# A change to a kernel

A Trainium2 kernel in raw Bass. Each change is traced through the code before it is run; then its result is given, and at the end why.

## The inputs

From the reference program:

~~~python
D_MODEL = 1024
BATCH = 1
SEQ = 512
DEPTH = 2
GRID_W = 64
CTX_LEN = 256
N_MIXERS = 2
N_HEADS = 16
HEAD_DIM = D_MODEL // N_HEADS
WIN_ROWS = 8
WIN_COLS = 16
CONV_WIDTH = 3
MLP_MULT = 4
D_FF = MLP_MULT * D_MODEL
N_CONV_LAYERS = (DEPTH + 1) // 2
N_ATTN_LAYERS = DEPTH // 2
RMS_EPS = 1e-6
NEG_INF = -1e30
ATTN_SCALE = HEAD_DIM ** -0.5
kernel_name = "hybrid_conv_natten_dit_block"
_drawn_inputs = setup_inputs
def setup_inputs(seed: int = 0) -> dict:
    key = jax.random.key(seed)
    ks = jax.random.split(key, 17)
    D = D_MODEL
    def nrm(k, shape, s):
        return jax.random.normal(k, shape, jnp.float32) * s
    return {
        "x": nrm(ks[0], (BATCH, SEQ, D), 1.0),
        "c": nrm(ks[1], (BATCH, D), 1.0),
        "ctx": nrm(ks[2], (BATCH, CTX_LEN, D), 1.0),
        "c_ctx": nrm(ks[3], (D,), 1.0),
        "norm1_g": 1.0 + nrm(ks[4], (DEPTH, D), 0.02),
        "norm2_g": 1.0 + nrm(ks[5], (DEPTH, D), 0.02),
        "ada_w": nrm(ks[6], (DEPTH, D, 6 * D), D ** -0.5),
        "ada_b": nrm(ks[7], (DEPTH, 6 * D), 0.01),
        "conv_in_w": nrm(ks[8], (N_CONV_LAYERS, D, 3 * D), D ** -0.5),
        "conv_w": nrm(ks[9], (N_CONV_LAYERS, CONV_WIDTH, D), CONV_WIDTH ** -0.5),
        "conv_out_w": nrm(ks[10], (N_CONV_LAYERS, D, D), D ** -0.5),
        "attn_qkv_w": nrm(ks[11], (N_ATTN_LAYERS, D, 3 * D), D ** -0.5),
        "attn_rpb": nrm(ks[12], (N_ATTN_LAYERS, N_HEADS, 2 * WIN_ROWS - 1, 2 * WIN_COLS - 1), 0.1),
        "attn_out_w": nrm(ks[13], (N_ATTN_LAYERS, D, D), D ** -0.5),
        "mlp_w1": nrm(ks[14], (DEPTH, D, D_FF), D ** -0.5),
        "mlp_w2": nrm(ks[15], (DEPTH, D_FF, D), D_FF ** -0.5),
        "final_g": 1.0 + nrm(ks[16], (D,), 0.02),
    }
def setup_inputs(seed=0):
    import zlib
    import numpy as np
    out = dict(_drawn_inputs(seed))
    spreads = {}
    factors = {'norm2_g': 3.351, 'attn_rpb': 64.0, 'final_g': 23.506, 'ctx': 64.0, 'c_ctx': 8.0}
    for name, (base, spread) in spreads.items():
        noise = np.random.default_rng([zlib.crc32(name.encode()), seed]).standard_normal(out[name].shape)
        drawn = base * np.exp(spread * noise) if base else spread * noise
        out[name] = __import__('jax').numpy.asarray(drawn.astype(out[name].dtype))
    for name, factor in factors.items():
        out[name] = (out[name] * factor).astype(out[name].dtype)
    return out
~~~

## The kernel

This version passes the check below. Parts that the changes do not touch are left out, as marked.

~~~python
from contextlib import ExitStack
import numpy as np
import concourse.bass as bass
from concourse import mybir
F32 = mybir.dt.float32
F32R = mybir.dt.float32r
ALU = mybir.AluOpType
ACT = mybir.ActivationFunctionType
AX_X = mybir.AxisListType.X
P = 128
D = 1024
KT = D // P
LAT, CTX = 512, 256
TOK = LAT + CTX
ROWS, COLS = 8, 64
# ... lines 16 to 18 left out
CHUNKS = F // D
EPS = 1e-6
MASKED = -1e30
LOWEST = -3.0e38
ATTN_SCALE = DH ** -0.5
# ... lines 24 to 26 left out
U_ATTN = U_MLP[0] + 2 * KT * CHUNKS
U_ATTN_OUT = U_ATTN + 3 * KT
U_MLP[1] = U_ATTN_OUT + KT
UNITS = U_MLP[1] + 2 * KT * CHUNKS
PRO = KT
WIDTH = [24, 32, 32, 24]
KEYS = [[(0, 64), (128, 256)], [(128, 384)], [(256, 512)], [(384, 512), (64, 128)]]
KEY_TILES = [
    [(0, 0, 64, 0), (1, 0, 128, 64)],
    [(1, 0, 128, 0), (2, 0, 128, 128)],
    [(2, 0, 128, 0), (3, 0, 128, 128)],
    [(3, 0, 128, 0), (0, 64, 128, 64)],
# ... lines 39 to 45 stand in the diff
def constants():
    ident = np.eye(P, dtype=np.float32)
# ... lines 48 to 56 left out
NCONST = 2 * P + 96
def free(view, dims):
    return bass.AP(view.tensor, view.offset, [list(view.ap[0])] + dims)
def build(nc, x, c, ctx, c_ctx, norm1_g, norm2_g, ada_w, ada_b, conv_in_w, conv_w, conv_out_w,
          attn_qkv_w, attn_rpb, attn_out_w, mlp_w1, mlp_w2, final_g, consts, out):
    base = (nc.sbuf_base + 63) // 64 * 64
    def at(name, shape, dt, word):
        assert base + 4 * (word + int(np.prod(shape[1:]))) <= nc.sbuf_usable_end, name
        return nc.alloc_sbuf_tensor_at(name, shape, dt, offset=base + 4 * word)
    o_x = 0
    o_h = o_x + KT * TOK
    o_g = o_h + 2 * KT * TOK
    o_s = o_g + 2 * KT * TOK
    o_wr = o_s + 6400
    o_ar = o_wr + 2 * KT * P
    o_wh = o_ar + 2 * KT * P
    o_wl = o_wh + 4 * KT * P
    o_acc = o_wl + 4 * KT * P
# ... lines 75 to 81 stand in the diff
    PRA = at("param_rows_a", [80, P], F32, o_h + KT * TOK)
    PRB = at("param_rows_b", [96, P], F32, o_h + KT * TOK + P)
# ... lines 84 to 86 left out
    GH_ = at("g_hi", [P, KT, TOK], F32R, o_g)
    GL_ = at("g_lo", [P, KT, TOK], F32R, o_g + KT * TOK)
    ADAF = at("ada_first", [P, KT, 2 * D], F32, o_g)
    OH = at("o_hi", [P, KT, LAT], F32R, o_g)
    OL = at("o_lo", [P, KT, LAT], F32R, o_g + KT * LAT)
    QH = at("q_hi", [P, 2, LAT], F32R, o_g + 2 * KT * LAT)
    QL = at("q_lo", [P, 2, LAT], F32R, o_g + 2 * KT * LAT + 2 * LAT)
    PTH = at("pt_hi", [P, 4, 2 * P], F32R, o_g + 2 * KT * LAT + 4 * LAT)
# ... lines 95 to 102 stand in the diff
    GF = at("conv_g", [P, 2, TOK], F32, o_s + 6 * TOK + 32)
    RR = at("relu", [P, 2, TOK], F32, o_s)
    AA = at("relu2", [P, 2, TOK], F32, o_s + 2 * TOK)
    T1 = at("normed", [P, 2, TOK], F32, o_s)
    HF = at("modulated", [P, 2, TOK], F32, o_s + 2 * TOK)
    AROW = at("ada_first_rows", [2, 4, 512], F32, o_s + 2 * TOK)
    SQ = at("squares", [P, 2, TOK], F32, o_s + 4096)
# ... lines 110 to 112 left out
    WH = at("w_hi", [P, 4, KT, P], F32R, o_wh)
    WL = at("w_lo", [P, 4, KT, P], F32R, o_wl)
    AC = at("ada_acc", [P, 2, 2, 512], F32, o_acc)
    DI = at("inv_diag", [P, TOK // P, P], F32, o_acc)
    EE = at("probs", [P, 2, 2, 512], F32, o_acc)
# ... lines 118 to 122 left out
    MSKR = at("window_masks", [P, 3, 32], F32R, w)
    w += 96
    ONES = at("ones", [P, P], F32, w)
    w += P
    PT_ = at("params", [P, 176], F32, w)
    w += 176
    ADA = at("ada", [P, 2, 2, 48], F32, w)
    w += 192
    AM = at("scale_terms", [P, 4, 2, KT], F32, w)
# ... lines 132 to 145 stand in the diff
    with ExitStack() as es:
        PS = es.enter_context(nc.psum_tensor("ps", [P, 4, 1024], F32))
        PSB = PS[:, :, :].rearrange("p s (b n) -> p (s b) n", b=2)
        def sem(name):
            return es.enter_context(nc.semaphore(name))
        x_in = [sem(f"x_in{t}") for t in range(TOK // P)]
        pa_in, pb_in, const_in, rpb_in, scratch_in = map(sem, ("pa_in", "pb_in", "const_in", "rpb_in", "scratch_in"))
# ... lines 153 to 159 stand in the diff
        hi_done, lo_done, units_done, act_evac, dve_evac = map(sem, (
            "hi_done", "lo_done", "units_done", "act_evac", "dve_evac"))
        ada_used, ada_red, ada_step, ada_set, am_set = map(sem, (
            "ada_used", "ada_red", "ada_step", "ada_set", "am_set"))
        sq_done, ss_done, ms_done, rms_done, rec_done, diag_done, inv_done = map(sem, (
# ... lines 165 to 171 stand in the diff
        y_out, yt_mm, row_done = map(sem, ("y_out", "yt_mm", "row_done"))
        block = es.enter_context(nc.Block())
# ... lines 174 to 176 left out
        def evac_counts(phase, i, s):
# ... lines 178 to 182 left out
            a, d = {"mlp0": (2 + KT, PRO + 3 * KT), "mlp1": (2 + KT + CHUNKS * KT, PRO + (4 + CHUNKS) * KT),
                    "attn_out": (2 + KT + CHUNKS * KT, PRO + (3 + CHUNKS) * KT)}[phase]
# ... lines 185 to 190 stand in the diff
        ADA_CONV = [[] for _ in range(12)]
        for b_, first in enumerate((0, 2, 5, 8)):
# ... lines 193 to 199 left out
        def _(sp):
# ... lines 201 to 210 left out
            def load(phase, i, s, src):
                u = unit_index(phase, i, s)
                sp.wait_ge(lo_done, u + 1)
                sp.dma_start(WR[:, s % 2, :, :], src).then_inc(w_in[s % 2], 16)
# ... lines 215 to 223 left out
            def mlp(layer, phase):
                w1 = mlp_w1[layer].rearrange("(k p) n -> p k n", p=P)
                w2 = mlp_w2[layer].rearrange("(k p) n -> p k n", p=P)
                with sp.Fori(0, CHUNKS) as i:
                    for s in range(KT):
                        load(phase, i, s, w1[:, :, bass.ds(i * D + s * P, P)])
                    for s in range(KT):
# ... lines 231 to 244 stand in the diff
            mlp(1, "mlp1")
            for k in range(KT):
                sp.wait_ge(row_done, k + 1)
                sp.dma_start(out[0].rearrange("(t p) n -> p t n", p=P)[:, :, k * P:(k + 1) * P],
                             OUTB[:, k, :, :]).then_inc(out_done, 16)
            sp.wait_ge(out_done, 16 * KT)
        @block.gpsimd
        def _(pool):
# ... lines 253 to 277 left out
                        n += 1
            with pool.Fori(0, 4) as i:
# ... lines 280 to 286 stand in the diff
        @block.tensor
        def _(pe):
            def unit_mms(slot, wslots, hi, lo, tok, ready=None):
                segs = SEG[tok]
                for k in range(KT):
                    for p_ in range(3):
                        wt, rt = ((WH, hi), (WL, hi), (WH, lo))[p_]
                        if ready and p_ != 1:
                            pe.wait_ge(ready[p_ // 2], ready[2] + k + 1)
                        for sl, ws in zip(slot, wslots):
                            for a, b in segs:
                                mm = pe.matmul(PS[:, sl, a:b], wt[:, ws, k, :], rt[:, k, a:b],
                                               start=(k == 0 and p_ == 0), stop=(k == KT - 1 and p_ == 2))
                            if k == KT - 1 and p_ == 2:
                                mm.then_inc(units_done, 1)
            def wait_unit(phase, i, s):
                u = unit_index(phase, i, s)
                pe.wait_ge(lo_done, u + 3)
# ... lines 305 to 322 left out
            def norm(n, tok):
                pe.wait_ge(ss_done, 6 * (n + 1))
                for sq in (SS, SQ[:, 1, :]):
                    if sq is not SS:
                        pe.wait_ge(sq_done, KT * (n + 1))
                    for g, (a, b) in enumerate(SEG[tok]):
                        for t in range(a // P, b // P):
                            mm = pe.matmul(PS[:, 2, g * 512 + t:g * 512 + t + 1], sq[:, t * P:(t + 1) * P], ONES[:, 0:1],
                                           start=(sq is SS and t == a // P), stop=(sq is not SS), skip_group_check=True)
                        if sq is not SS:
                            mm.then_inc(ms_done, 1)
# ... lines 334 to 394 left out
            def mlp(layer, phase, tok, norm_no):
                with pe.Fori(0, CHUNKS) as i:
                    for s in range(2 * KT):
# ... lines 398 to 406 left out
                        else:
# ... lines 408 to 414 left out
                            else:
                                unit_mms([s % 4], [s % 4], GH_, GL_, tok)
# ... lines 417 to 514 stand in the diff
            norm_inverse(3, LAT)
            mlp(1, "mlp1", LAT, 3)
            norm(4, LAT)
            norm_inverse(4, LAT)
            for k in range(KT):
# ... lines 520 to 522 left out
                for t in range(LAT // P):
                    mm = pe.transpose(PS[:, k % 2, t * P:(t + 1) * P], HF[:, k % 2, t * P:(t + 1) * P], IDN)
                mm.then_inc(yt_mm, 1)
        @block.scalar
        def _(act):
            for r, src in ((40, conv_w[0].rearrange("j (k p) -> (j k) p", p=P)),
                           (64, c.rearrange("b (k p) -> (b k) p", p=P)), (72, c_ctx.rearrange("(k p) -> k p", p=P))):
                act.dma_start(PRA[r:r + src.shape[0], :], src).then_inc(pa_in, 16)
            act.dma_start(CO[:, :], consts).then_inc(const_in, 16)
            for t in range(1, TOK // P, 2):
                src = x[0, t * P:(t + 1) * P, :] if t < 4 else ctx[0, (t - 4) * P:(t - 3) * P, :]
# ... lines 534 to 542 stand in the diff
                half = {"conv_in": i * 6, "conv_out": U_CONV_OUT // 2, "mlp0": U_MLP[0] // 2 + i * 8,
                        "attn": U_ATTN // 2 + i * 6, "attn_out": U_ATTN_OUT // 2,
                        "mlp1": U_MLP[1] // 2 + i * 8}[phase] + (s + 2) // 2
                split_hi((u, half), (s + 2) % 4)
            def squares(n, k, wait, tok):
# ... lines 548 to 550 left out
                dst = SS if k == 0 else SQ[:, k % 2, :]
# ... lines 552 to 560 left out
            def norm(n, tok, ada):
                if ada is not None:
                    act.wait_ge(am_set, 2 * (n + 1))
                for k in range(KT):
                    act.wait_ge(t1_done, n * KT + k + 1)
                    if ada is None:
                        if k >= 2:
                            act.wait_ge(yt_mm, k - 1)
                        act.activation(HF[:, k % 2, 0:LAT], T1[:, k % 2, 0:LAT], ACT.Copy,
                                       scale=PT_[:, 32 + k:33 + k]).then_inc(y_out, 1)
                        continue
                    layer, sh = ada
                    if k >= 2:
                        act.wait_ge(h_done, n * KT + k - 1)
                    for cond, (a, b) in enumerate(SEG[tok]):
                        ins = act.activation(HH[:, k, a:b], T1[:, k % 2, a:b], ACT.Identity,
                                             bias=ADA[:, layer, cond, sh + k:sh + k + 1], scale=AM[:, n, cond, k:k + 1])
                    ins.then_inc(h_hi, 1)
                    act.activation(HF[:, k % 2, 0:LAT], T1[:, k % 2, 0:LAT], ACT.Identity,
                                   bias=ADA[:, layer, 0, sh + k:sh + k + 1], scale=AM[:, n, 0, k:k + 1]).then_inc(hf_lat, 1)
# ... lines 581 to 619 left out
            def mlp(layer, phase, tok, norm_next):
                tiles = KT + layer * CHUNKS * KT
                def chunk(i, last):
                    for s in range(2 * KT):
                        if not (last and layer == 1 and s >= 2 * KT - 2):
                            split_ahead(phase, i, s)
                        if s < KT:
# ... lines 627 to 634 left out
                            act.activation(RR[:, s % 2, 0:tok], PS[:, s % 4, 0:tok], ACT.Relu).then_inc(act_evac, 1)
                            act.wait_ge(act_evac, evac_counts(phase, i, s + 1)[0])
                            act.activation(GH_[:, s, 0:tok], RR[:, s % 2, 0:tok], ACT.Square).then_inc(g_hi, 1)
                        elif last:
                            squares(norm_next, s - KT, (dve_evac, evac_counts(phase, i, s + 1)[1]), tok)
# ... lines 640 to 687 stand in the diff
            root(3, LAT)
# ... lines 689 to 693 left out
        def _(dve):
            def split_lo(u, slot):
# ... lines 696 to 701 stand in the diff
                if k == 0 or k == KT - 1:
# ... lines 703 to 706 left out
                dve.tensor_tensor(SS[:, 0:tok], SS[:, 0:tok], SQ[:, k % 2, 0:tok], ALU.add).then_inc(ss_done, 1)
            def norm(n, tok, ada, meanwhile=None):
# ... lines 709 to 780 left out
            def ada_out(slot, tile):
                for cond in range(2):
                    dve.tensor_tensor(ADA[:, 0, cond, bass.ds(tile, 4)], PS[:, slot, TOK + 4 * cond:TOK + 4 * cond + 4],
                                      PT_[:, bass.ds(tile + 80, 4)], ALU.add).then_inc(ada_set, 1)
            def residual(slot, k, layer, gate, tok, by_column=False):
# ... lines 786 to 789 left out
                ins = dve.scalar_tensor_tensor(xk, y, ADA[:, layer, 0, gate + k:gate + k + 1], xk, ALU.mult, ALU.add)
                if tok > LAT:
# ... lines 792 to 798 stand in the diff
                dve.tensor_copy(XL[:, k, :], PS[:, k % 4, 0:LAT])
                dve.tensor_copy(XC[:, k, :], PS[:, k % 4, LAT:TOK]).then_inc(dve_evac, 1)
                if k == 1:
                    dve.wait_ge(silu_e, 1)
                    dve.tensor_scalar(CT[:, 1, :], CT[:, 0, :], 1.0, None, ALU.add).then_inc(silu_d, 1)
                    dve.wait_ge(silu_d, 1)
                    dve.reciprocal(CT[:, 2, :], CT[:, 1, :]).then_inc(silu_r, 1)
# ... lines 806 to 908 left out
            dve.tensor_tensor(ADA[:, 1, :, :], ADA[:, 1, :, :], free(PT_[:, 128:129], [[0, 2], [1, 48]]),
# ... lines 910 to 979 stand in the diff
                residual(s % 4, s, 1, 16, LAT, by_column=True)
# ... lines 981 to 1008 left out
~~~

## The check

Each version is built for the chip and then run in the instruction-level simulator with its race detector on. The run must end, and the outputs must be finite and agree with the reference within bounds. A version can fail by a data race, a semaphore race, a deadlock, NaN or inf, wrong values, a read of memory that it has not written, or a refusal by the build. The simulator fills memory that was never written with NaN and refuses most reads of bytes that still belong to an earlier tile. The race detector takes semaphore waits and drains, with what follows from them, as order. Queue order serves between TensorE's matmuls and transposes, except in the row-tile case below; on another engine it does not order a compute instruction's write after an earlier compute instruction's read, whatever the distance. It also counts as data races, when nothing orders them, two engines on one PSUM bank and 32-partition quadrant, reads included; two matmuls from different row tiles of one tiling mode into one bank and quadrant; and two Pool instructions in which different Q7 cores both read or both write the same 16 partitions, the cores being counted from each operand's start partition. A wait on an engine's compute instruction covers its earlier compute instructions. Most reads of SBUF or PSUM bytes last written under another tensor's name are refused, padding included.

## Change 1, to the kernel above

~~~diff
--- before.py
+++ after.py
@@ -39,7 +39,12 @@
 ]
 Q_ORDER = [(0, 64, 0), (128, 512, 64), (64, 128, 448)]
 MASK_OF = [0, 1, 1, 2]
-GROUPS, GH = 4, 4
+GROUPS = 4
+PARTS = {0: [("q", 1)], 1: [("k_lat", 1), ("k_ctx", 1)], 2: [("q", 2)], 3: [("k_lat", 2)], 4: [("k_ctx", 2)],
+         5: [("v", 0)], 6: [("v", 1)], 7: [("v", 2)]}
+PARTS_FIRST, PARTS_GROUP = 6, 9
+PARTS_ALL = PARTS_FIRST + PARTS_GROUP * (GROUPS - 1) + 3
+UNIT_PARTS = [1, 3, 4, 6, 9, 9]
 BPITCH = 47
 BHEAD = 15 * BPITCH + 15
 BRUN = ROWS * BPITCH
@@ -75,7 +80,7 @@
     o_misc = o_acc + 2 * 2 * 512
     XL = at("x_latent", [P, KT, LAT], F32, o_x)
     XC = at("x_context", [P, KT, CTX], F32, o_x + KT * LAT)
-    BT = at("bias_rows", [P, GH, BRUN], F32, o_x + KT * LAT)
+    BT = at("bias_rows", [P, 2, 2, BRUN], F32, o_x + KT * LAT)
     HH = at("h_hi", [P, KT, TOK], F32R, o_h)
     HL = at("h_lo", [P, KT, TOK], F32R, o_h + KT * TOK)
     XN = at("x_rows", [P, TOK // P, D], F32, o_h)
@@ -95,8 +100,11 @@
     PTL = at("pt_lo", [P, 4, 2 * P], F32R, o_g + 2 * KT * LAT + 4 * LAT + 8 * P)
     KH = at("k_hi", [P, 2, TOK], F32R, o_s)
     KL = at("k_lo", [P, 2, TOK], F32R, o_s + 2 * TOK)
-    VH = at("v_hi", [P, 6, 2 * P], F32R, o_s + 4 * TOK)
-    VL = at("v_lo", [P, 6, 2 * P], F32R, o_s + 4 * TOK + 12 * P)
+    o_end = o_misc + NCONST + 2 * P + 96 + 496
+    v_at = [[[o_s + 4 * TOK + 12 * P * part + 4 * P * b for b in range(3)] for part in range(2)],
+            [[o_ar, o_ar + 4 * P, o_ar + 8 * P], [o_ar + 12 * P, o_x + KT * LAT + 4 * BRUN, o_end]]]
+    VH, VL = ([[at(f"v_{what}{buf}_{b}", [P, 2, 2 * P], F32R, v_at[buf][part][b]) for b in range(3)]
+               for buf in range(2)] for part, what in enumerate(("hi", "lo")))
     CS_ = at("conv_c", [P, 2, TOK], F32, o_s)
     UU = at("conv_u", [P, 2, TOK + 8], F32, o_s + 2 * TOK)
     YY = at("conv_y", [P, 2, TOK + 8], F32, o_s + 4 * TOK + 16)
@@ -132,14 +140,14 @@
     w += 64
     CSI = at("silu_c", [P, KT, 2], F32, w)
     w += 16
-    CT = at("silu_tmp", [P, 3, 16], F32, w)
-    w += 48
+    CT = at("silu_tmp", [P, 3, 16], F32, o_s + 3600)
     JUNK = at("unused_copy", [P, 2, P], F32, o_s + 4 * TOK)
     RMS = at("rms", [P, 2, 8], F32, w)
     w += 16
     EPSC = at("epsilon", [P, 1], F32, w)
     w += 8
     SM = at("softmax_small", [P, 2, 5, 2], F32, w)
+    assert w <= o_end
     IDN = CO[:, 0:P]
     scratch = nc.dram_tensor("rpb_scratch", (HEADS, BHEAD), F32).ap()
     bias_rows = nc.dram_tensor("bias_rows_dram", (P, HEADS, BRUN), F32).ap()
@@ -153,7 +161,8 @@
         af_in = [sem(f"ada_first_in{k}") for k in range(KT)]
         w_in = [sem(f"w_in{s}") for s in range(2)]
         a_in = [sem(f"ada_in{s}") for s in range(2)]
-        rows_in, bias_in, out_done = map(sem, ("rows_in", "bias_in", "out_done"))
+        rows_in, out_done = map(sem, ("rows_in", "out_done"))
+        bias_in = [sem(f"bias_in{b}") for b in range(2)]
         ones_set, rpb_zero, rpb_rev, par_t, sel_set, silu_e, silu_d, silu_r, silu_done, af_mm, af_rows = map(sem, (
             "ones_set", "rpb_zero", "rpb_rev", "par_t", "sel_set", "silu_e", "silu_d", "silu_r", "silu_done",
             "ada_first_mm", "ada_first_rows"))
@@ -165,7 +174,7 @@
             "sq_done", "ss_done", "ms_done", "rms_done", "rec_done", "diag_done", "inv_done"))
         t1_done, hf_lat, hf_ctx, h_hi, h_done = map(sem, ("t1_done", "hf_lat", "hf_ctx", "h_hi", "h_done"))
         y_done, y_mid, g_hi, g_done, a_done = map(sem, ("y_done", "y_mid", "g_hi", "g_done", "a_done"))
-        qk_hi, v_mm, v_hi, qkv_done = map(sem, ("qk_hi", "v_mm", "v_hi", "qkv_done"))
+        part_mm, part_hi, part_done = map(sem, ("part_mm", "part_hi", "part_done"))
         s_mm, m_ctx, m_all, m_neg, e_done, r_done, p_done, pt_mm, pt_hi, pt_done, o_mm, o_hi, o_done = map(sem, (
             "s_mm", "m_ctx", "m_all", "m_neg", "e_done", "r_done", "p_done", "pt_mm", "pt_hi", "pt_done",
             "o_mm", "o_hi", "o_done"))
@@ -185,6 +194,14 @@
             if phase == "attn_out":
                 return a, d + s
             return a + i * KT + min(max(s, 0), KT), d + i * KT + min(s, 0) + max(s - KT, 0)
+        def part_count(g, n):
+            return PARTS_FIRST + PARTS_GROUP * g + sum(len(PARTS[m]) for m in range(n))
+        def parts(g, n):
+            return [part for part in PARTS[n] if g < GROUPS - 1 or part[1] == 1 and part[0] != "v"]
+        def parts_of_unit(u):
+            return (1, 3, 6, 6)[u] if u < 4 else PARTS_FIRST + PARTS_GROUP * ((u - 4) // 6) + UNIT_PARTS[(u - 4) % 6]
+        def item_pair(g, n):
+            return 2 * g + n // 4
         def unit_index(phase, i, s):
             return {"conv_in": U_CONV_IN + i * 12, "conv_out": U_CONV_OUT, "mlp0": U_MLP[0] + i * 16,
                     "attn": U_ATTN + i * 12, "attn_out": U_ATTN_OUT, "mlp1": U_MLP[1] + i * 16}[phase] + s
@@ -231,14 +248,32 @@
                         load(phase, i, KT + s, w2[:, bass.ds(i * KT, KT), s * P:(s + 1) * P])
             mlp(0, "mlp0")
             qkv = attn_qkv_w[0].rearrange("(k p) n -> p k n", p=P)
+            def bias_rows_load(pair):
+                if pair >= 2:
+                    sp.wait_ge(m_neg, 4 * (pair - 1))
+                sp.dma_start(BT[:, pair % 2, :, :], bias_rows[:, 2 * pair:2 * pair + 2, :]).then_inc(bias_in[pair % 2], 16)
+            def load_qkv(u, what, tile):
+                load("attn", 0, u, qkv[:, :, what * D + tile * P:what * D + (tile + 1) * P])
+            load_qkv(0, 0, 0)
+            load_qkv(1, 1, 0)
+            load_qkv(2, 2, 0)
+            load_qkv(3, 2, 1)
             sp.wait_ge(rows_in, 16 * ROWS)
-            with sp.Fori(0, 2) as i:
-                for gg in range(2):
-                    for s in range(6):
-                        load("attn", i, 6 * gg + s, qkv[:, :, bass.ds(i * 4 * P + (2 * gg + s % 2) * P + (s // 2) * D, P)])
-                    sp.wait_ge(h_done, 3 * KT)
-                    sp.wait_ge(m_neg, 16 * i + 8 * gg + 1)
-                    sp.dma_start(BT[:, :, :], bias_rows[:, bass.ds(i * 2 * GH + gg * GH, GH), :]).then_inc(bias_in, 16)
+            sp.wait_ge(h_done, 3 * KT)
+            bias_rows_load(0)
+            bias_rows_load(1)
+            for g in range(GROUPS):
+                u = 4 + 6 * g
+                load_qkv(u, 0, 2 * g + 1)
+                if g:
+                    bias_rows_load(2 * g + 1)
+                load_qkv(u + 1, 1, 2 * g + 1)
+                if g < GROUPS - 1:
+                    load_qkv(u + 2, 0, 2 * g + 2)
+                    load_qkv(u + 3, 1, 2 * g + 2)
+                    bias_rows_load(2 * g + 2)
+                    load_qkv(u + 4, 2, 2 * g + 2)
+                    load_qkv(u + 5, 2, 2 * g + 3)
             aout = attn_out_w[0].rearrange("(k p) n -> p k n", p=P)
             for s in range(KT):
                 load("attn_out", 0, s, aout[:, :, s * P:(s + 1) * P])
@@ -280,7 +315,7 @@
                 for n in range(8):
                     j = n % 4
                     keys = ROWS * WIDTH[j] + CTX
-                    pool.wait_ge(r_done, i * 8 + n + 2)
+                    pool.wait_ge(r_done, i * 8 + n + 1)
                     e = EE[:, n % 2, :, 0:keys]
                     pool.tensor_tensor(e, e, free(SM[:, n % 2, 4, 0:1], [[1, 2], [0, keys]]), ALU.mult)\
                         .then_inc(p_done, 1)
@@ -417,98 +452,115 @@
             mlp(0, "mlp0", TOK, 1)
             norm(2, TOK)
             norm_inverse(2, TOK)
-            def scores(i, gg, n):
-                pp, j = n // 4, n % 4
-                wide = WIDTH[j]
-                loc = ROWS * wide
-                if n >= 2:
-                    pe.wait_ge(e_done, 16 * i + 8 * gg + n - 1)
+            def scores(g, n):
+                pair, j, item = item_pair(g, n), n % 4, 8 * g + n
+                loc = ROWS * WIDTH[j]
+                if j == 0:
+                    pe.wait_ge(part_done, PARTS_FIRST // 2 if pair == 0 else
+                               part_count(g, 2) if pair % 2 else part_count(g - 1, 5))
+                if item >= 2:
+                    pe.wait_ge(e_done, item - 1)
                 for hh in range(2):
                     bank = PSB[:, 2 * (n % 2) + hh, :]
                     rows = slice(64 * hh, 64 * hh + 64)
                     pe.matmul(bank[:, 0:loc], SELR[rows, :],
-                              free(MSKR[rows, MASK_OF[j], 0:wide], [[1, wide], [0, ROWS]]),
+                              free(MSKR[rows, MASK_OF[j], 0:WIDTH[j]], [[1, WIDTH[j]], [0, ROWS]]),
                               start=True, stop=False, skip_group_check=True)
                     for p_, (qt, kt) in enumerate(((QH, KH), (QH, KL), (QL, KH))):
-                        q = qt[rows, pp, P * j:P * (j + 1)]
+                        q = qt[rows, pair % 2, P * j:P * (j + 1)]
                         at_ = 0
                         for a, b in KEYS[j]:
-                            pe.matmul(bank[:, at_:at_ + b - a], q, kt[rows, pp, a:b], start=False, stop=False,
+                            pe.matmul(bank[:, at_:at_ + b - a], q, kt[rows, pair % 2, a:b], start=False, stop=False,
                                       skip_group_check=True)
                             at_ += b - a
-                        mm = pe.matmul(bank[:, loc:loc + CTX], q, kt[rows, pp, LAT:TOK],
+                        mm = pe.matmul(bank[:, loc:loc + CTX], q, kt[rows, pair % 2, LAT:TOK],
                                        start=False, stop=(p_ == 2), skip_group_check=True)
                 mm.then_inc(s_mm, 1)
-            def transposes(i, gg, n):
-                j = n % 4
-                wide = WIDTH[j]
-                pe.wait_ge(p_done, 16 * i + 8 * gg + n + 1)
-                if n >= 1:
-                    pe.wait_ge(pt_done, 16 * i + 8 * gg + n + 1)
+            def transposes(g, n):
+                j, item = n % 4, 8 * g + n
+                pe.wait_ge(p_done, item + 1)
+                if item >= 1:
+                    pe.wait_ge(pt_done, item)
                 for t in range(4):
                     for hh in range(2):
-                        e = EE[:, n % 2, hh, :]
-                        first = KEY_TILES[j][t][3] if t < 2 else ROWS * wide + (t - 2) * P
-                        src = e[:, first:first + P]
-                        mm = pe.transpose(PS[:, 2, (2 * t + hh) * P:(2 * t + hh + 1) * P], src, IDN)
+                        first = KEY_TILES[j][t][3] if t < 2 else ROWS * WIDTH[j] + (t - 2) * P
+                        mm = pe.transpose(PS[:, 2, (2 * t + hh) * P:(2 * t + hh + 1) * P],
+                                          EE[:, n % 2, hh, first:first + P], IDN)
                 mm.then_inc(pt_mm, 1)
-            def values(i, gg, n):
-                pp, j = n // 4, n % 4
-                pe.wait_ge(pt_done, 16 * i + 8 * gg + n + 2)
-                if n >= 2:
-                    pe.wait_ge(o_done, 16 * i + 8 * gg + n - 1 + 1)
+            def values(g, n):
+                j, item = n % 4, 8 * g + n
+                pe.wait_ge(pt_done, item + 1)
+                if item >= 1:
+                    pe.wait_ge(o_done, item)
                 tiles = [kt[:3] for kt in KEY_TILES[j]] + [(4, 0, P), (5, 0, P)]
                 for t, (vt, r0, r1) in enumerate(tiles):
                     for p_, (a, b) in enumerate(((VH, PTH), (VH, PTL), (VL, PTH))):
-                        mm = pe.matmul(PSB[:, 6 + n % 2, 0:2 * P], a[r0:r1, vt, pp * P:(pp + 1) * P], b[r0:r1, t, :],
+                        mm = pe.matmul(PSB[:, 6, 0:2 * P],
+                                       a[g % 2][vt // 2][r0:r1, vt % 2, n // 4 * P:(n // 4 + 1) * P], b[r0:r1, t, :],
                                        start=(t == 0 and p_ == 0), stop=(t == 3 and p_ == 2), skip_group_check=True)
                 mm.then_inc(o_mm, 1)
+            def qk_parts(parts_, ready=None):
+                for k in range(KT):
+                    for p_ in range(3):
+                        wt, rt = ((WH, HH), (WL, HH), (WH, HL))[p_]
+                        if ready and p_ != 1:
+                            pe.wait_ge(ready[p_ // 2], ready[2] + k + 1)
+                        for bank, ws, a, b in parts_:
+                            mm = pe.matmul(PSB[:, bank, 0:b - a], wt[:, ws, k, :], rt[:, k, a:b],
+                                           start=(k == 0 and p_ == 0), stop=(k == KT - 1 and p_ == 2))
+                            if k == KT - 1 and p_ == 2:
+                                mm.then_inc(part_mm, 1)
+            def v_part(bank, ws, third):
+                for t in range(2):
+                    tt = 2 * third + t
+                    for k in range(KT):
+                        for p_, (ht, wt) in enumerate(((HH, WH), (HL, WH), (HH, WL))):
+                            mm = pe.matmul(PSB[:, bank, t * 2 * P:(t + 1) * 2 * P], ht[:, k, tt * P:(tt + 1) * P],
+                                           wt[:, ws:ws + 2, k, :], start=(k == 0 and p_ == 0),
+                                           stop=(k == KT - 1 and p_ == 2), skip_group_check=True)
+                mm.then_inc(part_mm, 1)
+            def part(g, what, which, count):
+                u = 4 + 6 * g + {"q": 2 * which - 2, "k_lat": 2 * which - 1, "k_ctx": 2 * which - 1, "v": 4}[what]
+                wait_unit("attn", 0, u + (what == "v"))
+                pe.wait_ge(part_done, count)
+                if what == "v":
+                    v_part(7, u % 4, which)
+                else:
+                    a, b = {"q": (0, LAT), "k_lat": (0, LAT), "k_ctx": (LAT, TOK)}[what]
+                    qk_parts([(7, u % 4, a, b)])
             pe.wait_ge(sel_set, 2)
-            with pe.Fori(0, 2) as i:
-                for gg in range(2):
-                    for s in range(4):
-                        wait_unit("attn", i, 6 * gg + s)
-                        if s == 0:
-                            pe.wait_ge(r_done, 16 * i + 8 * gg + 1)
-                            pe.wait_ge(dve_evac, PRO + (3 + CHUNKS) * KT)
-                        if s == 2:
-                            pe.wait_ge(pt_done, 16 * i + 8 * gg + 1)
-                        if s == 3:
-                            pe.wait_ge(o_done, 16 * i + 8 * gg + 1)
-                        unit_mms([s], [(6 * gg + s) % 4], HH, HL, LAT if s < 2 else TOK,
-                                 (h_hi, h_done, 2 * KT) if s == 0 else None)
-                    wait_unit("attn", i, 6 * gg + 5)
-                    a = (6 * gg + 4) % 4
-                    for t in range(6):
-                        if t == 0:
-                            pe.wait_ge(qkv_done, 14 * i + 7 * gg + 1)
-                        if t == 4:
-                            pe.wait_ge(qkv_done, 14 * i + 7 * gg + 2)
-                        for k in range(KT):
-                            for p_, (ht, wt) in enumerate(((HH, WH), (HL, WH), (HH, WL))):
-                                mm = pe.matmul(PSB[:, t // 2, (t % 2) * 256:(t % 2) * 256 + 256], ht[:, k, t * P:(t + 1) * P],
-                                               wt[:, a:a + 2, k, :], start=(k == 0 and p_ == 0),
-                                               stop=(k == KT - 1 and p_ == 2), skip_group_check=True)
-                        if t % 2:
-                            mm.then_inc(v_mm, 1)
-                    pe.wait_ge(v_mm, 6 * i + 3 * gg + 3)
-                    pe.nop().then_inc(units_done, 1)
-                    pe.nop().then_inc(units_done, 1)
-                    pe.wait_ge(qkv_done, 14 * i + 7 * gg + 7)
-                    scores(i, gg, 0)
-                    scores(i, gg, 1)
-                    for n in range(8):
-                        transposes(i, gg, n)
-                        if n + 2 < 8:
-                            scores(i, gg, n + 2)
-                        values(i, gg, n)
+            pe.wait_ge(dve_evac, PRO + (3 + CHUNKS) * KT)
+            wait_unit("attn", 0, 1)
+            qk_parts([(0, 0, 0, LAT), (2, 1, 0, LAT), (3, 1, LAT, TOK)], (h_hi, h_done, 2 * KT))
+            wait_unit("attn", 0, 3)
+            v_part(4, 2, 0)
+            scores(0, 0)
+            v_part(5, 2, 1)
+            scores(0, 1)
+            v_part(6, 2, 2)
+            for g in range(GROUPS):
+                for n in range(8):
+                    ahead = parts(g, n)
+                    if n == 0:
+                        pe.wait_ge(part_done, part_count(g, 0))
+                    transposes(g, n)
+                    if ahead:
+                        part(g, *ahead[0], part_count(g, n))
+                    values(g, n)
+                    if 8 * g + n + 2 < 8 * GROUPS:
+                        scores(*divmod(8 * g + n + 2, 8))
+                    if len(ahead) > 1:
+                        part(g, *ahead[1], part_count(g, n) + 1)
+                    if g == GROUPS - 1 and n == 1:
+                        pe.wait_ge(part_mm, PARTS_ALL)
+                        pe.nop().then_inc(units_done, U_ATTN_OUT - U_ATTN)
             for s in range(KT):
                 wait_unit("attn_out", 0, s)
                 if s == 0:
-                    pe.wait_ge(e_done, 32)
-                if s < 4:
-                    pe.wait_ge(o_done, 32 + 1)
-                else:
+                    pe.wait_ge(e_done, 8 * GROUPS)
+                    pe.wait_ge(part_done, PARTS_ALL)
+                    pe.wait_ge(o_done, 8 * GROUPS)
+                if s >= 4:
                     wait_slot("attn_out", 0, s)
                 unit_mms([s % 4], [s % 4], OH, OL, LAT)
             norm(3, LAT)
@@ -534,9 +586,12 @@
                 act.dma_start(XN[:, t, :], src).then_inc(x_in[t], 16)
             for k in range(1, KT, 2):
                 act.dma_start(ADAF[:, k, :], ada_w[0, k * P:(k + 1) * P, 0:2 * D]).then_inc(af_in[k], 16)
-            def split_hi(u, slot):
+            def split_hi(u, slot, used=None):
                 act.wait_ge(w_in[slot % 2], 16 * u[1] + 16)
-                act.wait_ge(units_done, u[0] + PRO - 3)
+                if used:
+                    act.wait_ge(part_mm, used)
+                else:
+                    act.wait_ge(units_done, u[0] + PRO - 3)
                 act.activation(WH[:, slot, :, :], WR[:, slot % 2, :, :], ACT.Copy).then_inc(hi_done, 1)
             def split_ahead(phase, i, s):
                 u = unit_index(phase, i, s + 2)
@@ -640,48 +695,69 @@
                 with act.Fori(0, CHUNKS - 1) as i:
                     chunk(i, False)
                 chunk(CHUNKS - 1, True)
+            def split_attn(u):
+                split_hi((U_ATTN + u, (U_ATTN + u) // 2), u % 4, parts_of_unit(u - 4) if u >= 4 else None)
             mlp(0, "mlp0", TOK, 2)
             root(2, TOK)
+            split_attn(2)
             norm(2, TOK, (1, 0))
-            with act.Fori(0, 2) as i:
-                for gg in range(2):
-                    def exps(n):
-                        keys = ROWS * WIDTH[n % 4] + CTX
-                        act.wait_ge(m_neg, 16 * i + 8 * gg + n + 2)
-                        for hh in range(2):
-                            ins = act.activation(EE[:, n % 2, hh, 0:keys], PSB[:, 2 * (n % 2) + hh, 0:keys], ACT.Exp,
-                                                 bias=SM[:, n % 2, 2, hh:hh + 1], accum_out=SM[:, n % 2, 3, hh:hh + 1])
-                        ins.then_inc(e_done, 1)
-                    for s in range(4):
-                        split_ahead("attn", i, 6 * gg + s)
-                        act.wait_ge(units_done, PRO + U_ATTN + 12 * i + 6 * gg + s + 1)
-                        if s < 2:
-                            for a, b, to in Q_ORDER:
-                                ins = act.activation(QH[:, s, to:to + b - a], PS[:, s, a:b], ACT.Copy, scale=ATTN_SCALE)
-                            ins.then_inc(qk_hi, 1)
-                        else:
-                            act.activation(KH[:, s - 2, :], PS[:, s, 0:TOK], ACT.Copy).then_inc(qk_hi, 1)
-                    for b in range(3):
-                        act.wait_ge(v_mm, 6 * i + 3 * gg + b + 1)
-                        act.activation(VH[:, 2 * b:2 * b + 2, :], PSB[:, b, :].rearrange("p (t n) -> p t n", t=2),
-                                       ACT.Copy).then_inc(v_hi, 1)
-                    exps(0)
-                    exps(1)
-                    split_ahead("attn", i, 6 * gg + 4)
-                    split_ahead("attn", i, 6 * gg + 5)
-                    for n in range(8):
-                        pp, j = n // 4, n % 4
-                        act.wait_ge(pt_mm, 16 * i + 8 * gg + n + 1)
-                        act.activation(PTH[:, :, :].rearrange("p t n -> p (t n)"), PS[:, 2, :], ACT.Copy).then_inc(pt_hi, 1)
-                        if n + 2 < 8:
-                            exps(n + 2)
-                        act.wait_ge(o_mm, 16 * i + 8 * gg + n + 1)
-                        for hh in range(2):
-                            rows = slice(64 * hh, 64 * hh + 64)
-                            dst = OH[rows, bass.ds(i * 4 + 2 * gg + pp, 1), P * j:P * (j + 1)]
-                            ins = act.activation(dst.rearrange("p a n -> p (a n)"),
-                                                 PSB[rows, 6 + n % 2, hh * P:(hh + 1) * P], ACT.Copy)
-                        ins.then_inc(o_hi, 1)
+            split_attn(3)
+            def exps(g, n):
+                keys = ROWS * WIDTH[n % 4] + CTX
+                act.wait_ge(m_neg, 8 * g + n + 1)
+                for hh in range(2):
+                    ins = act.activation(EE[:, n % 2, hh, 0:keys], PSB[:, 2 * (n % 2) + hh, 0:keys], ACT.Exp,
+                                         bias=SM[:, n % 2, 2, hh:hh + 1], accum_out=SM[:, n % 2, 3, hh:hh + 1])
+                ins.then_inc(e_done, 1)
+            def take_hi(what, which, g, count, bank):
+                act.wait_ge(part_mm, count)
+                if what == "v":
+                    if g >= 2:
+                        act.wait_ge(o_mm, 8 * (g - 1))
+                    act.activation(VH[g % 2][which][:, :, :], PSB[:, bank, :].rearrange("p (t n) -> p t n", t=2),
+                                   ACT.Copy).then_inc(part_hi, 1)
+                    return
+                if which >= 2:
+                    act.wait_ge(s_mm, 4 * (which - 1))
+                if what == "q":
+                    for a, b, to in Q_ORDER:
+                        ins = act.activation(QH[:, which % 2, to:to + b - a], PSB[:, bank, a:b], ACT.Copy, scale=ATTN_SCALE)
+                    ins.then_inc(part_hi, 1)
+                else:
+                    a, b = (0, LAT) if what == "k_lat" else (LAT, TOK)
+                    act.activation(KH[:, which % 2, a:b], PSB[:, bank, 0:b - a], ACT.Copy).then_inc(part_hi, 1)
+            take_hi("q", 0, 0, 1, 0)
+            take_hi("k_lat", 0, 0, 2, 2)
+            take_hi("k_ctx", 0, 0, 3, 3)
+            split_attn(4)
+            take_hi("v", 0, 0, 4, 4)
+            exps(0, 0)
+            split_attn(5)
+            take_hi("v", 1, 0, 5, 5)
+            take_hi("v", 2, 0, 6, 6)
+            for g in range(GROUPS):
+                for n in range(8):
+                    item = 8 * g + n
+                    act.wait_ge(pt_mm, item + 1)
+                    act.activation(PTH[:, :, :].rearrange("p t n -> p (t n)"), PS[:, 2, :], ACT.Copy).then_inc(pt_hi, 1)
+                    if item + 1 < 8 * GROUPS:
+                        exps(*divmod(item + 1, 8))
+                    ahead = parts(g, n)
+                    if n < 4 and g < GROUPS - 1:
+                        split_attn(6 + 6 * g + n)
+                    elif n in (4, 5):
+                        split_attn(4 + 6 * (g + 1) + n - 4 if g < GROUPS - 1 else U_ATTN_OUT - U_ATTN + n - 4)
+                    if ahead:
+                        what, which = ahead[0]
+                        take_hi(what, which + (0 if what == "v" else 2 * g), g + 1, part_count(g, n) + 1, 7)
+                    act.wait_ge(o_mm, item + 1)
+                    for hh in range(2):
+                        rows = slice(64 * hh, 64 * hh + 64)
+                        ins = act.activation(OH[rows, item_pair(g, n), P * (n % 4):P * (n % 4 + 1)],
+                                             PSB[rows, 6, hh * P:(hh + 1) * P], ACT.Copy)
+                    ins.then_inc(o_hi, 1)
+                    if len(ahead) > 1:
+                        take_hi(ahead[1][0], ahead[1][1] + 2 * g, g + 1, part_count(g, n) + 2, 7)
             for s in range(KT):
                 split_ahead("attn_out", 0, s)
                 squares(3, s, (dve_evac, PRO + (3 + CHUNKS) * KT + s + 1), LAT)
@@ -696,6 +772,8 @@
                 dve.wait_ge(hi_done, u + 1)
                 dve.tensor_tensor(WL[:, slot, :, :], WR[:, slot % 2, :, :], WH[:, slot, :, :].bitcast(F32),
                                   ALU.subtract).then_inc(lo_done, 1)
+            def split_attn(u):
+                split_lo(U_ATTN + u, u % 4)
             def split_ahead(phase, i, s):
                 split_lo(unit_index(phase, i, s + 2), (s + 2) % 4)
             def sums(n, k, tok):
@@ -792,7 +870,7 @@
                     ins = dve.scalar_tensor_tensor(XC[:, k, :], PS[:, slot, LAT:TOK],
                                                    ADA[:, layer, 1, gate + k:gate + k + 1], XC[:, k, :], ALU.mult, ALU.add)
                 ins.then_inc(dve_evac, 1)
-            for what in (lo_done, lo_done, ada_used, ada_used, a_done, a_done, m_neg, r_done, pt_done, o_done):
+            for what in (lo_done, lo_done, ada_used, ada_used, a_done, a_done):
                 dve.engine_nop().then_inc(what, 1)
             for k in range(KT):
                 dve.wait_ge(units_done, k + 1)
@@ -910,70 +988,83 @@
                               ALU.add).then_inc(ada_set, 1)
             scale_terms(2, 1, KT, 8, 18 + 49 + 16)
             scale_terms(3, 1, 3 * KT, 32, 18 + 49 + 16)
-            norm(2, TOK, (1, 0))
-            with dve.Fori(0, 2) as i:
-                for gg in range(2):
-                    def maxima(n):
-                        wide = WIDTH[n % 4]
-                        loc = ROWS * wide
-                        item = 16 * i + 8 * gg + n
-                        b0 = 2 * (n % 2)
-                        dve.wait_ge(s_mm, item + 1)
-                        dve.reduce_max(SM[:, n % 2, 0, :], PSB[:, b0:b0 + 2, loc:loc + CTX], AX_X,
-                                       negate=True).then_inc(m_ctx, 1)
-                        for hh in range(2):
-                            s_loc = PSB[:, b0 + hh, 0:loc].rearrange("p (c r) -> p c r", r=ROWS)
-                            last = BRUN - 1 - (8 if n % 4 == 0 else 0)
-                            bias = free(BT[:, 2 * (n // 4) + hh, last:last + 1], [[-1, wide], [-BPITCH, ROWS]])
-                            dve.tensor_tensor_reduce(s_loc, s_loc, bias, 1.0, LOWEST, ALU.add,
-                                                     ALU.max, SM[:, n % 2, 1, hh:hh + 1]).then_inc(m_all, 1)
-                        dve.wait_ge(m_all, 32 * i + 16 * gg + 2 * n + 2)
-                        dve.wait_ge(m_ctx, item + 1)
-                        dve.scalar_tensor_tensor(SM[:, n % 2, 2, :], SM[:, n % 2, 1, :], -1.0, SM[:, n % 2, 0, :],
-                                                 ALU.mult, ALU.min).then_inc(m_neg, 1)
-                    def recip(n):
-                        dve.wait_ge(e_done, 16 * i + 8 * gg + n + 1)
-                        dve.reciprocal(SM[:, n % 2, 4, :], SM[:, n % 2, 3, :]).then_inc(r_done, 1)
-                    for s in range(4):
-                        split_ahead("attn", i, 6 * gg + s)
-                        dve.wait_ge(qk_hi, 8 * i + 4 * gg + s + 1)
-                        if s < 2:
-                            for a, b, to in Q_ORDER:
-                                ins = dve.scalar_tensor_tensor(
-                                    QL[:, s, to:to + b - a], PS[:, s, a:b], ATTN_SCALE,
-                                    QH[:, s, to:to + b - a].bitcast(F32), ALU.mult, ALU.subtract)
-                            ins.then_inc(qkv_done, 1)
-                        else:
-                            dve.tensor_tensor(KL[:, s - 2, :], PS[:, s, 0:TOK], KH[:, s - 2, :].bitcast(F32),
-                                              ALU.subtract).then_inc(qkv_done, 1)
-                    for b in range(3):
-                        dve.wait_ge(v_hi, 6 * i + 3 * gg + b + 1)
-                        dve.tensor_tensor(VL[:, 2 * b:2 * b + 2, :], PSB[:, b, :].rearrange("p (t n) -> p t n", t=2),
-                                          VH[:, 2 * b:2 * b + 2, :].bitcast(F32), ALU.subtract).then_inc(qkv_done, 1)
-                    dve.wait_ge(bias_in, 32 * i + 16 * gg + 16)
-                    maxima(0)
-                    recip(0)
-                    maxima(1)
-                    split_ahead("attn", i, 6 * gg + 4)
-                    split_ahead("attn", i, 6 * gg + 5)
-                    for n in range(8):
-                        pp, j = n // 4, n % 4
-                        dve.wait_ge(pt_hi, 16 * i + 8 * gg + n + 1)
-                        dve.tensor_tensor(PTL[:, :, :].rearrange("p t n -> p (t n)"), PS[:, 2, :],
-                                          PTH[:, :, :].bitcast(F32).rearrange("p t n -> p (t n)"),
-                                          ALU.subtract).then_inc(pt_done, 1)
-                        if n + 1 < 8:
-                            recip(n + 1)
-                        if n + 2 < 8:
-                            maxima(n + 2)
-                        dve.wait_ge(o_hi, 16 * i + 8 * gg + n + 1)
-                        for hh in range(2):
-                            rows = slice(64 * hh, 64 * hh + 64)
-                            ft = bass.ds(i * 4 + 2 * gg + pp, 1)
-                            lo, hi = (o.rearrange("p a n -> p (a n)") for o in
-                                      (OL[rows, ft, P * j:P * (j + 1)], OH[rows, ft, P * j:P * (j + 1)].bitcast(F32)))
-                            ins = dve.tensor_tensor(lo, PSB[rows, 6 + n % 2, hh * P:(hh + 1) * P], hi, ALU.subtract)
-                        ins.then_inc(o_done, 1)
+            norm(2, TOK, (1, 0), lambda: split_attn(2))
+            split_attn(3)
+            def maxima(g, n):
+                wide, pair, item = WIDTH[n % 4], item_pair(g, n), 8 * g + n
+                loc = ROWS * wide
+                b0 = 2 * (n % 2)
+                if n % 4 == 0:
+                    dve.wait_ge(bias_in[pair % 2], 16 * (pair // 2 + 1))
+                dve.wait_ge(s_mm, item + 1)
+                dve.reduce_max(SM[:, n % 2, 0, :], PSB[:, b0:b0 + 2, loc:loc + CTX], AX_X,
+                               negate=True).then_inc(m_ctx, 1)
+                for hh in range(2):
+                    s_loc = PSB[:, b0 + hh, 0:loc].rearrange("p (c r) -> p c r", r=ROWS)
+                    last = BRUN - 1 - (8 if n % 4 == 0 else 0)
+                    bias = free(BT[:, pair % 2, hh, last:last + 1], [[-1, wide], [-BPITCH, ROWS]])
+                    dve.tensor_tensor_reduce(s_loc, s_loc, bias, 1.0, LOWEST, ALU.add,
+                                             ALU.max, SM[:, n % 2, 1, hh:hh + 1]).then_inc(m_all, 1)
+                dve.wait_ge(m_all, 2 * item + 2)
+                dve.wait_ge(m_ctx, item + 1)
+                dve.scalar_tensor_tensor(SM[:, n % 2, 2, :], SM[:, n % 2, 1, :], -1.0, SM[:, n % 2, 0, :],
+                                         ALU.mult, ALU.min).then_inc(m_neg, 1)
+            def recip(g, n):
+                dve.wait_ge(e_done, 8 * g + n + 1)
+                dve.reciprocal(SM[:, n % 2, 4, :], SM[:, n % 2, 3, :]).then_inc(r_done, 1)
+            def take_lo(what, which, g, count, bank):
+                dve.wait_ge(part_hi, count)
+                if what == "v":
+                    dve.tensor_tensor(VL[g % 2][which][:, :, :], PSB[:, bank, :].rearrange("p (t n) -> p t n", t=2),
+                                      VH[g % 2][which][:, :, :].bitcast(F32), ALU.subtract).then_inc(part_done, 1)
+                elif what == "q":
+                    for a, b, to in Q_ORDER:
+                        ins = dve.scalar_tensor_tensor(
+                            QL[:, which % 2, to:to + b - a], PSB[:, bank, a:b], ATTN_SCALE,
+                            QH[:, which % 2, to:to + b - a].bitcast(F32), ALU.mult, ALU.subtract)
+                    ins.then_inc(part_done, 1)
+                else:
+                    a, b = (0, LAT) if what == "k_lat" else (LAT, TOK)
+                    dve.tensor_tensor(KL[:, which % 2, a:b], PSB[:, bank, 0:b - a], KH[:, which % 2, a:b].bitcast(F32),
+                                      ALU.subtract).then_inc(part_done, 1)
+            take_lo("q", 0, 0, 1, 0)
+            take_lo("k_lat", 0, 0, 2, 2)
+            take_lo("k_ctx", 0, 0, 3, 3)
+            split_attn(4)
+            take_lo("v", 0, 0, 4, 4)
+            maxima(0, 0)
+            recip(0, 0)
+            split_attn(5)
+            take_lo("v", 1, 0, 5, 5)
+            take_lo("v", 2, 0, 6, 6)
+            for g in range(GROUPS):
+                for n in range(8):
+                    item = 8 * g + n
+                    if item + 1 < 8 * GROUPS:
+                        maxima(*divmod(item + 1, 8))
+                    dve.wait_ge(pt_hi, item + 1)
+                    dve.tensor_tensor(PTL[:, :, :].rearrange("p t n -> p (t n)"), PS[:, 2, :],
+                                      PTH[:, :, :].bitcast(F32).rearrange("p t n -> p (t n)"),
+                                      ALU.subtract).then_inc(pt_done, 1)
+                    if item + 1 < 8 * GROUPS:
+                        recip(*divmod(item + 1, 8))
+                    ahead = parts(g, n)
+                    if n < 4 and g < GROUPS - 1:
+                        split_attn(6 + 6 * g + n)
+                    elif n in (4, 5):
+                        split_attn(4 + 6 * (g + 1) + n - 4 if g < GROUPS - 1 else U_ATTN_OUT - U_ATTN + n - 4)
+                    if ahead:
+                        what, which = ahead[0]
+                        take_lo(what, which + (0 if what == "v" else 2 * g), g + 1, part_count(g, n) + 1, 7)
+                    dve.wait_ge(o_hi, item + 1)
+                    for hh in range(2):
+                        rows = slice(64 * hh, 64 * hh + 64)
+                        cols = slice(P * (n % 4), P * (n % 4 + 1))
+                        ins = dve.tensor_tensor(OL[rows, item_pair(g, n), cols], PSB[rows, 6, hh * P:(hh + 1) * P],
+                                                OH[rows, item_pair(g, n), cols].bitcast(F32), ALU.subtract)
+                    ins.then_inc(o_done, 1)
+                    if len(ahead) > 1:
+                        take_lo(ahead[1][0], ahead[1][1] + 2 * g, g + 1, part_count(g, n) + 2, 7)
             for s in range(KT):
                 split_ahead("attn_out", 0, s)
                 dve.wait_ge(units_done, PRO + U_ATTN_OUT + s + 1)
~~~

### Trace

1. Hunks in order.
 - Constants: `GH` goes; `PARTS`, `PARTS_FIRST = 6`, `PARTS_GROUP = 9`, `PARTS_ALL` and `UNIT_PARTS` arrive.
 - Buffers: `BT` becomes two pair slots. V gets two buffers; buffer 1 lies in the ada rows, behind `BT`, and at `o_end`. `CT` moves to `o_s + 3600`.
 - Semaphores: `bias_in` becomes two; `part_mm`, `part_hi` and `part_done` replace `qk_hi`, `v_mm`, `v_hi` and `qkv_done`. The pre-increments of `m_neg`, `r_done`, `pt_done` and `o_done` go.
 - SP: new order of QKV and bias loads. Pool: `r_done` threshold one lower.
 - - PE, ACT, DVE: one pipeline over 32 items, with the projections for later items in bank 7, scores in banks 0-3, transposes in 4-5 and output in 6.

2. Space. The offsets give `o_x` 0, `o_h` 6144, `o_g` 18432, `o_s` 30720, `o_wr` 37120, `o_ar` 39168, `o_wh` 41216, `o_wl` 45312, `o_acc` 49408, `o_misc` 51456. `NCONST` is 352, so `o_end` is 51456 + 352 + 256 + 96 + 496 = 52656. The last V tile ends at 53168 words, 212672 bytes. The Trainium skill's SBUF page gives about 208 KiB usable, 212992 bytes, leaving 320 bytes for `base`, whose value is not printed. It may fit; nothing printed shows an overflow.

3. Aliases. `BT` takes 4 * 376 = 1504 words, and the V tile behind it ends at 2016 of the 2048 words of `XC`. `CT` at 3600..3648 lies past `AROW` (1536..3584) and before `SQ` (4096). Lines 110 to 112 are left out, so other tenants cannot be checked. Bias loads 0 and 1 follow `sp.wait_ge(h_done, 3 * KT)`, after the last norm that uses `XC`. No overlap shows.

4. Do the first projections and scores get ordered banks? q goes to bank 0, k to 2 and 3, V to 4, 5, 6. `scores(0, 0)` waits `part_done` at 3, so banks 0, 2 and 3 have been read by ACT and DVE. Item 1 follows on the same PE queue under that wait. Before `transposes(0, 0)` PE waits `part_count(0, 0) = 6`, which frees 4, 5 and 6. These are ordered.

5. Startup cycle? DVE runs three takes, `split_attn(4)`, V part 0, `maxima(0, 0)`, `recip(0, 0)`, `split_attn(5)`, then V parts 1 and 2. PE needs none of the later ones to issue `scores(0, 0)`, and item 1 has no `e_done` wait. ACT does `exps(0, 0)` on `m_neg` 1. SP has issued bias pairs 0 and 1 (no `m_neg` wait, since `pair >= 2` fails) and units 4 and 5: at `g = 0`, `if g:` skips the bias load between them. Startup proceeds.

6. Weight slots. `split_attn(u)` waits `parts_of_unit(u - 4)`. For unit 10 that is `parts_of_unit(6)` = 6 + 0 + `UNIT_PARTS[2]` = 10, the part for q of pair 2. For unit 11 it is 6 + `UNIT_PARTS[3]` = 12, k of pair 2, whose second part is issued at `n = 4`. The counts match the order of `PARTS`.

7. Q and K buffers. Pair p waits `s_mm >= 4 * (p - 1)`. Pair 2 at `g = 0, n = 2` needs 4, and item 3's scores were issued at `n = 1`. Pair 3 at `g = 1, n = 0` needs 8, and item 7's scores come at `g = 0, n = 5`. No cycle here.

8. SP against `m_neg`, early loads. For `g = 0` SP loads units 4 to 7, then `bias_rows_load(2)`, which waits `m_neg >= 4`, then V units 8 and 9. DVE's `split_attn(8)` sits at `n = 2`, and at the start of that step it runs `maxima` of item 3, making `m_neg` 4. The wait is met just ahead of the split.

9. SP at `g = 1`: `u = 10`, `load_qkv(10, ...)`, then `if g: bias_rows_load(3)`, then `load_qkv(11, ...)`. `bias_rows_load(3)` runs `sp.wait_ge(m_neg, 4 * (pair - 1))`, which is 8. The value is genuinely needed: pair 3 overwrites `BT[:, 1]`, read by items 4 to 7. When is unit 11 wanted?

10. On DVE at `g = 0, n = 5`: `maxima(*divmod(item + 1, 8))` is item 6, the seventh increment, so `m_neg` is 7. Item 7's maxima stands at the start of `n = 6`. Later in `n = 5` comes `split_attn(4 + 6 * (g + 1) + n - 4)`, which is `split_attn(11)`. That runs `dve.wait_ge(hi_done, u + 1)` for unit 11.

11. `hi_done` for unit 11 comes from ACT at its own `n = 5`: `split_hi` first waits `w_in[slot % 2]`, slot 3, so `w_in[1]` at `16 * u[1] + 16`, which needs unit 11's DMA. That DMA stands on SP behind the wait for `m_neg` 8. Could the removed pre-increment have supplied one? The changed line reads `for what in (lo_done, lo_done, ada_used, ada_used, a_done, a_done)`, without `m_neg`, and the only printed increment of `m_neg` is one per maxima.

12. The ring closes: SP waits for the eighth `m_neg`; DVE cannot reach item 7's maxima until unit 11 is split; ACT cannot split it before the DMA; SP cannot issue the DMA. Could another queue break it? `load` is only on SP, and DVE's instructions run in queue order. PE cannot help, since no PE increment feeds `w_in` or `m_neg`. The hang does not depend on timing.

13. Is step 10 reached? At `n = 4` DVE runs maxima of item 5, then `split_attn(10)`. Unit 10's load precedes the bias wait on SP and itself needs only the low split of unit 8 (made at `n = 2`), so `n = 4` passes. The run arrives at `n = 5`.

14. Remaining places, briefly. `PTH` is rewritten after `pt_mm`, which covers the previous `values` on PE. `EE` for item+1 is written after item-1's transposes. Bank 6 waits `o_done >= item`. The `units_done` jump of 24 waits for `part_mm` 36 = 6 + 27 + 3. No earlier race appears in these lines.

15. Ranking. The hang in the first group's sixth item is certain on every schedule; the tight space total is only a possibility that the builder's assert would show. The forecast is a deadlock among SP, ACT and DVE over unit 11 and the bias rows of pair 3.

Verdict before the run: it deadlocks (chance of passing: 4 in 100).

### Result

The version failed with a data race.

~~~text
RaceCondition: Single-core race (core 0)
WRITE(silu_tmp_109) without proper synchronization with prior op WRITE(ada_first_62) that updates ada_first_in7 to 16, but this WRITE only waited on ada_first_in7 >= 0. The prior op is SDMA packets on HWDGE queue of Activation (qActDynamicHW) engines 0,1,2,3,4,5,6,7,8,9,10,11,12,13,14,15 (#10 on engine 0).
Prior Instruction I-6711 : ACT DMACopy out=[dt.float32@ada_first_62_set+14336:[[16384, 128], [1, 2048]]] in=[dt.float32@in_ada_w_dram_set+5505024:[[6144, 128], [1, 2048]]] queue=qActDynamicHW mode=Copy oob_is_err=True cce_op=AluOpType.bypass single_packet=False ant_dge_precooked=True  update:S[ada_first_in7]+=16
Current Instruction I-6718 : ACT Activation wait:S[act_evac]>=2 out=[dt.float32@silu_tmp_109_set:[[48, 128], [1, 16]]] in=[dt.float32@params_105_set+64:[[176, 128], [1, 16]], 0, -1, 0] func=ActivationFunctionType.Exp  update:S[silu_e]++1
~~~

## Trying a fix

The prior write is the ACT DMA of `ADAF` with k = 7; the current one is ACT's first `silu_tmp` write, which waits only for `act_evac` 2, never for `ada_first_in7`. `ADAF` begins at `o_g` = 18432 and holds 16384 words, to 34816. Its element 14336 is word 32768, so that DMA covers `o_s + 2048` to `o_s + 4096`. The changed `CT` at `o_s + 3600` lies inside. Step 3 compared `AROW` and `SQ` but not `ADAF`. `CT` needs 48 words idle during startup. A wait would still let it destroy weights. Its old place would enlarge the nearly full total. `AM[:, 2:4]` gives 32 words, first needed for layer 1, and `SM` is first needed in attention; placed next to each other they hold `CT`. `JUNK` was there before.

~~~diff
--- before.py
+++ after.py
@@ -139,7 +139,9 @@
     AM = at("scale_terms", [P, 4, 2, KT], F32, w)
     w += 64
+    CT = at("silu_tmp", [P, 3, 16], F32, w - 32)
+    SM = at("softmax_small", [P, 2, 5, 2], F32, w)
+    w += 20
     CSI = at("silu_c", [P, KT, 2], F32, w)
     w += 16
-    CT = at("silu_tmp", [P, 3, 16], F32, o_s + 3600)
     JUNK = at("unused_copy", [P, 2, P], F32, o_s + 4 * TOK)
     RMS = at("rms", [P, 2, 8], F32, w)
@@ -147,5 +149,4 @@
     EPSC = at("epsilon", [P, 1], F32, w)
     w += 8
-    SM = at("softmax_small", [P, 2, 5, 2], F32, w)
     assert w <= o_end
     IDN = CO[:, 0:P]
~~~

`CT` takes the last 32 words of `AM` and the first 16 of `SM`, outside `ADAF`, so the reported pair no longer meets. The tail still needs 64 + 20 + 16 + 16 + 8 = 124 of its 128 words. Left-out initialisation of `AM` or `SM` is a small risk. The larger one is the ring of steps 9 to 12: unit 11 stands behind `m_neg` 8 while DVE is at 7. This patch leaves it, so a deadlock is likely to show next. Chance of passing: 4 in 100.

The patched version was refused by the build.

~~~text
AssertionError: SBUF tensor silu_c_110 offset=226960 not aligned to 32
  line 1098, in kernel: build(nc, *args)
  line 144, in build: CSI = at("silu_c", [P, KT, 2], F32, w)
  line 70, in at: return nc.alloc_sbuf_tensor_at(name, shape, dt, offset=base + 4 * word)
~~~

### A second try, on top of the first

The first cause was not reached by the check: the build refused the patch, which fell short because `w += 20` put `silu_c` at byte 226960, 80 after `softmax_small` at 226880, and 226960 leaves 16 over a multiple of 32. `SM` has to be followed by a multiple of 8 words. With 24 the tail is 64 + 24 + 16 + 16 + 8 = 128 words, exactly what `o_end` reserves. The fault of steps 9 to 12 would still stand behind it: SP waits for `m_neg` 8 before loading unit 11, while DVE at `g = 0, n = 5` has given 7 and needs that unit. The buffer wait is right, its place is not. With unit 11 loaded first, DVE passes its split and gives the eighth at `n = 6`. The same swap serves units 17 and 23.

~~~diff
--- before.py
+++ after.py
@@ -141,5 +141,5 @@
     CT = at("silu_tmp", [P, 3, 16], F32, w - 32)
     SM = at("softmax_small", [P, 2, 5, 2], F32, w)
-    w += 20
+    w += 24
     CSI = at("silu_c", [P, KT, 2], F32, w)
     w += 16
@@ -267,7 +267,7 @@
                 u = 4 + 6 * g
                 load_qkv(u, 0, 2 * g + 1)
+                load_qkv(u + 1, 1, 2 * g + 1)
                 if g:
                     bias_rows_load(2 * g + 1)
-                load_qkv(u + 1, 1, 2 * g + 1)
                 if g < GROUPS - 1:
                     load_qkv(u + 2, 0, 2 * g + 2)
~~~

Every tensor of the tail starts on 32 bytes and `w` ends at `o_end`. On SP, unit 11 needs only the low split of unit 9, made at `n = 3`; the bias rows of pair 3 arrive after `n = 6` and are first read for item 12. Pair 4 waits for 12, given before unit 14 is split. Both known faults close. Left-out writers near `AM` and `SM`, and races past startup that no run has reached, remain the risk. Chance of passing: 68 in 100.

The patched version passed the check.

The pass bears out both moves together: `CT` no longer meets `ADAF`, and the ring over units 11, 17 and 23 is gone. It was not run on a chip, and the swap was not tested alone. Both faults are cured without an added wait. The three bias loads issue one weight load later; the prefetch stays. The counts of 124 and 128 tail words, and "A wait would still let it destroy weights", rest partly on left-out lines.

## Why change 1 failed

Two tensors placed by offset may share words only if, wherever one takes over from the other, its first write is ordered after every earlier access to those words under the other's name, and nothing written under that name is still to be read. The printed size and base of `ADAF` decide that here: it runs 4096 words past the start of `o_s`.

ACT issues the slice's DMA with `.then_inc(af_in[k], 16)`. Issuing it from ACT does not order its landing before ACT's next write; the Trainium skill's DMA page says that only the full semaphore count means the data landed. Before the change `CT` had words of its own, so no order was needed.

The second fault has another rule: in an in-order queue a wait also holds the loads behind it, so none of them may be what the signaller needs first. Before the change each group's six unit loads stood ahead of its bias wait.

A chip would be exposed to the overlap too: either the silu temporaries or the weight words can be lost.

The trace in hindsight. Step 3 is where it went wrong. It compared `CT` only with two buffers whose base is written `o_s` and ended "No overlap shows". Even among the buffers based there it missed two that span `CT`: `YY` at 3088..4640 and the middle `VH` tile of buffer 0 at 3584..4096; the message names neither. It assumed that nothing based on `o_g` reaches beyond `o_s`, though the printed line of `ADAF` gives 16384 words in a region of 12288. Step 14's "No earlier race appears in these lines" and step 15's ranking fall with it.

The ring of steps 9 to 13 stands on the printed code. No run showed it: the race stopped the first run, and the build refused the first try. The patched version does not have it, because `bias_rows_load(2 * g + 1)` now follows the load of `u + 1`. The possible overflow of step 2 did not occur. Its 320 bytes for `base` were misreckoned: the refusal places `silu_c` at byte 226960, past the 212992 that step 2 took as the end, so `base` is above 16 KiB and the offsets run up into the 224 KiB.

To carry over. When a change moves a small buffer into another region, compare its word range with the full extent of every printed tensor, including those based in the region before, and check which accesses to them, DMAs in flight and reads still to come included, are not ordered before its first write.
